# A change to a kernel

A Trainium2 kernel in Tile. Each change is traced through the code before it is run; then its result is given, and at the end why.

## The inputs

From the reference program:

~~~python
D_MODEL = 1024
BATCH = 1
SEQ = 128
DEPTH = 1
DEC_BATCH = 1
DEC_SEQ = 1024
PAST_LEN = 128
GRID_W = 64
MLA_HEADS = 8
Q_LORA = 384
KV_LORA = 256
QK_NOPE = 64
QK_ROPE = 32
V_DIM = 64
QK_SCALE = (QK_NOPE + QK_ROPE) ** -0.5
QBLK = 128
ROPE_BASE = 10000.0
HG_HEADS = 8
HG_DK = 64
HG_DV = 64
CHUNK = 16
D_FF = 2816
EPS = 1e-6
N_MOD = 9
MLA_W = MLA_HEADS * V_DIM
HG_KW = HG_HEADS * HG_DK
HG_W = HG_HEADS * HG_DV
IN_SPLITS = (Q_LORA, KV_LORA, QK_ROPE, HG_KW, HG_KW, HG_KW, HG_W, HG_W, D_MODEL, D_MODEL)
D_IN = Q_LORA + KV_LORA + QK_ROPE + 3 * HG_KW + 2 * HG_W + 2 * D_MODEL
kernel_name = "hybrid_mla_hgrn2_prefix_dit_step"
_drawn_inputs = setup_inputs
def setup_inputs(seed: int = 0) -> dict:
    key = jax.random.key(seed)
    ks = list(jax.random.split(key, 32))
    D = D_MODEL
    def nrm(shape, s=1.0):
        return s * jax.random.normal(ks.pop(), shape, jnp.float32)
    def gain(shape):
        return 1.0 + nrm(shape, 0.1)
    return {
        "x_prompt": nrm((BATCH, SEQ, D)),
        "x_sample": nrm((DEC_BATCH, DEC_SEQ, D)),
        "cache_ckv": nrm((DEC_BATCH, DEPTH, PAST_LEN, KV_LORA)),
        "cache_krope": nrm((DEC_BATCH, DEPTH, PAST_LEN, QK_ROPE)),
        "state_hgrn": nrm((DEC_BATCH, DEPTH, 2, HG_HEADS, HG_DK, HG_DV), 0.5),
        "c": nrm((DEC_BATCH, D)),
        "c_ctx": nrm((D,)),
        "w_ada": nrm((DEPTH, D, N_MOD * D), 0.5 * D ** -0.5),
        "b_ada": nrm((DEPTH, N_MOD * D), 0.01),
        "norm_g": gain((DEPTH, 3, D)),
        "ffn1_w1": nrm((DEPTH, D, D_FF), D ** -0.5),
        "ffn1_w3": nrm((DEPTH, D, D_FF), D ** -0.5),
        "ffn1_w2": nrm((DEPTH, D_FF, D), D_FF ** -0.5),
        "ffn2_w1": nrm((DEPTH, D, D_FF), D ** -0.5),
        "ffn2_w3": nrm((DEPTH, D, D_FF), D ** -0.5),
        "ffn2_w2": nrm((DEPTH, D_FF, D), D_FF ** -0.5),
        "w_in": nrm((DEPTH, D, D_IN), D ** -0.5),
        "q_norm_g": gain((DEPTH, Q_LORA)),
        "w_qb": nrm((DEPTH, Q_LORA, MLA_HEADS * (QK_NOPE + QK_ROPE)), Q_LORA ** -0.5),
        "kv_norm_g": gain((DEPTH, KV_LORA)),
        "w_kvb": nrm((DEPTH, KV_LORA, MLA_HEADS * (QK_NOPE + V_DIM)), KV_LORA ** -0.5),
        "w_up_attn": nrm((DEPTH, MLA_W, D), MLA_W ** -0.5),
        "hg_gamma": nrm((2, DEPTH + 1, HG_KW), 0.5),
        "hg_norm_g": gain((DEPTH, HG_DV)),
        "w_up_rec": nrm((DEPTH, HG_W, D), HG_W ** -0.5),
        "w_out": nrm((DEPTH, D, D), D ** -0.5),
        "final_g": gain((D,)),
    }
def setup_inputs(seed=0):
    import zlib
    import numpy as np
    out = dict(_drawn_inputs(seed))
    spreads = {}
    factors = {'cache_ckv': 8.0,
     'cache_krope': 8.0,
     'state_hgrn': 8.0,
     'b_ada': 2.716,
     'q_norm_g': 8.0,
     'w_qb': 2.747,
     'hg_norm_g': 5.551}
    for name, (base, spread) in spreads.items():
        noise = np.random.default_rng([zlib.crc32(name.encode()), seed]).standard_normal(out[name].shape)
        drawn = base * np.exp(spread * noise) if base else spread * noise
        out[name] = __import__('jax').numpy.asarray(drawn.astype(out[name].dtype))
    for name, factor in factors.items():
        out[name] = (out[name] * factor).astype(out[name].dtype)
    return out
~~~

## The kernel

This version passes the check below. Parts that the changes do not touch are left out, as marked.

~~~python
from contextlib import ExitStack
from itertools import chain
import concourse.bass as bass
import concourse.tile as tile
from concourse import mybir
from concourse.bass import ts
F32 = mybir.dt.float32
F32R = mybir.dt.float32r
U8 = mybir.dt.uint8
AF = mybir.ActivationFunctionType
ALU = mybir.AluOpType
AX = mybir.AxisListType
PSUM = bass.MemoryType.PSUM
DRAM = bass.MemoryType.DRAM
P = 128
D = 1024
KT = D // P
TL = 1024
TC = 128
T = TL + TC
TW = T + 4
CW = 384
NCH = T // CW
FF = 2816
NF = FF // P
# ... lines 26 to 31 stand in the diff
    lo, hi = c * CW, (c + 1) * CW
    r = []
    if lo < TL:
        r.append((lo, min(hi, TL), 0))
    if hi > TL:
        r.append((max(lo, TL), hi, 1))
    return r
def weave(gens):
    gens = list(gens)
    while gens:
        for g in list(gens):
            try:
                yield next(g)
            except StopIteration:
                gens.remove(g)
class Trunk:
# ... lines 48 to 53 stand in the diff
            self.wp = st.enter_context(tc.tile_pool(name="wp", bufs=1))
            self.tp = st.enter_context(tc.tile_pool(name="tp", bufs=25))
            self.dp = st.enter_context(tc.tile_pool(name="dp", bufs=1, space=DRAM))
            self.consts()
            self.xs = self.dp.tile([KT, P, T], F32, name="xs")
            self.modt = self.cp.tile([P, 9, KT, 2], F32, name="modt")
            self.gs = self.cp.tile([P, 3, KT, 2], F32, name="gs")
            with ExitStack() as s1:
                self.ffn_pools(s1)
                self.x = []
                for k in range(KT):
# ... lines 65 to 84 stand in the diff
                self.ffn_pools(s1)
                self.ffn(1, 8, 3)
    def new_rs(self):
        self.rs = self.tt(F32, "rs")
    def tt(self, dt, name):
        return self.tp.tile([P, TW], dt, tag="T", name=name)
    def consts(self):
        nc, cp, a = self.nc, self.cp, self.a
        self.cc = cp.tile([P, KT, 2], F32, name="cc")
# ... lines 94 to 99 left out
        mf = self.tt(F32, "maskf")[:, : 5 * P]
        nc.scalar.dma_start(mf, a["mask"])
        nc.vector.tensor_copy(self.mask.rearrange("p a b -> p (a b)"), mf)
        self.ones = cp.tile([P, P], F32, name="ones")
        nc.vector.memset(self.ones, 1.0 / D)
# ... lines 105 to 108 left out
        self.onesq = cp.tile([P, P], F32, name="onesq")
        nc.vector.memset(self.onesq, 1.0 / 384)
# ... lines 111 to 114 left out
        self.bada = self.vec[:, 0:72].rearrange("p (m k) -> p m k", m=9)
        self.ng = self.vec[:, 72:96].rearrange("p (m k) -> p m k", m=3)
        self.fg = self.vec[:, 96:104]
        self.qg = self.vec[:, 104:107]
# ... lines 119 to 121 left out
        mx = cp.tile([P, 8], F32, name="lbmx")
        e0 = cp.tile([P, 8], F32, name="lbe0")
        e1 = cp.tile([P, 8], F32, name="lbe1")
        nc.vector.tensor_tensor(mx, g0, g1, ALU.max)
        nc.vector.tensor_sub(e0, g0, mx)
        nc.vector.tensor_sub(e1, g1, mx)
        nc.scalar.activation(e0, e0, AF.Exp)
        nc.scalar.activation(e1, e1, AF.Exp)
        nc.vector.tensor_add(mx, e0, e1)
        nc.vector.reciprocal(mx, mx)
        self.lb = cp.tile([P, 8], F32, name="lb")
        self.lb1 = cp.tile([P, 8], F32, name="lb1")
        nc.vector.tensor_mul(self.lb, e0, mx)
        nc.vector.tensor_scalar(self.lb1, self.lb, -1.0, 1.0, ALU.mult, ALU.add)
        nc.vector.tensor_scalar(self.lb, self.lb, LB_MIN, None, ALU.max)
        self.sc = cp.tile([P, KT, 32], F32, name="sc")
        nc.vector.memset(self.sc, 0.0)
# ... lines 139 to 144 stand in the diff
        wh = self.wp.tile(shape, F32R, tag="wh", bufs=3, name="wh")
        self.nc.scalar.copy(wh, raw)
        wl = self.wp.tile(shape, F32R, tag="wl", bufs=3, name="wl")
        self.nc.gpsimd.tensor_sub(wl, raw, wh)
        return wh, wl
    def load_w(self, src, kt, m):
# ... lines 151 to 161 stand in the diff
                    ps[32 * g : 32 * g + 32, :],
                    self.sc[:, k, :],
                    w[:, 256 * g : 256 * g + 256],
                    start=(k == 0),
                    stop=(k == KT - 1),
                    tile_position=(0, 32 * g),
                    skip_group_check=True,
                )
            yield
        row = self.fp.tile([P, 256], F32, tag="rt", bufs=1, name="adar")
        nc.scalar.copy(row, ps)
        pt = self.pp.tile([P, 2, P], F32, tag="ps1", bufs=1, name="adat")
        for q in range(2):
            nc.tensor.transpose(pt[:, q, :], row[:, q * P : (q + 1) * P], self.ident)
        nc.vector.tensor_tensor(
            self.modt[:, m].rearrange("p (g q) j -> p q g j", q=2),
            pt.rearrange("p q (g r) -> p q g r", r=32)[:, :, :, 0:2],
# ... lines 179 to 184 stand in the diff
            nc.vector.scalar_tensor_tensor(
                self.gs[:, m // 3],
                self.modt[:, m],
                1.0,
                self.ng[:, m // 3].unsqueeze(2).to_broadcast([P, KT, 2]),
# ... lines 190 to 200 stand in the diff
            nc.vector.tensor_sub(self.xl[k][:, T : T + 2], sh, self.xh[k][:, T : T + 2])
    def lnexp(self):
        self.tc.keep_in_program_order(self.nc.scalar.preload_act_table_set("natural_log_exp_and_others"))
    def rstd(self, r, ps, w=CW):
        nc = self.nc
        t = self.fp.tile([P, CW], F32, tag="rt", bufs=1, name="rt")[:, :w]
        nc.scalar.activation(r, ps, AF.Ln, bias=self.epst)
        nc.scalar.activation(r, r, AF.Exp, scale=-0.5)
        nc.vector.scalar_tensor_tensor(t, ps, EPS, r, ALU.add, ALU.mult)
        nc.vector.scalar_tensor_tensor(t, t, -0.5, r, ALU.mult, ALU.mult)
        nc.vector.scalar_tensor_tensor(r, t, 1.5, r, ALU.add, ALU.mult)
    def stat(self, c, k):
# ... lines 213 to 219 stand in the diff
            nc.scalar.activation(sq, xv, AF.Square)
        if k:
            nc.gpsimd.tensor_add(acc, acc, sq)
# ... lines 223 to 229 stand in the diff
        nc = self.nc
        for lo, hi, s in segs(c):
            g = self.gs[:, i, k, s : s + 1]
            xv, hv = self.x[k][:, lo:hi], self.xh[k][:, lo:hi]
            nc.scalar.activation(hv, xv, AF.Identity, scale=g)
            nc.vector.scalar_tensor_tensor(self.xl[k][:, lo:hi], xv, g, hv, ALU.mult, ALU.subtract)
    def finish(self, c):
        nc = self.nc
        cs = slice(c * CW, (c + 1) * CW)
        for k in range(KT):
            t = self.fp.tile([P, CW], F32, tag="sl", bufs=3, name="nt")
            nc.vector.scalar_tensor_tensor(
                t, self.x[k][:, cs], self.fg[:, k : k + 1], self.rs[:, cs], ALU.mult, ALU.mult
            )
            nc.sync.dma_start(self.o["yT"][k][:, cs], t)
    def mm3(self, ps, terms, start=True, stop=True):
        nc = self.nc
        n = len(terms)
        for i, (wh, wl, xh, xl) in enumerate(terms):
            nc.tensor.matmul(ps, wh, xh, start=start and i == 0, stop=False)
            nc.tensor.matmul(ps, wh, xl, start=False, stop=False)
            nc.tensor.matmul(ps, wl, xh, start=False, stop=stop and i == n - 1)
    def dense(self, w, c, tag, bufs, m=P):
        g = self.dense_g(w, c, tag, bufs, m)
        while True:
            try:
                next(g)
            except StopIteration as e:
                return e.value
    def dense_g(self, w, c, tag, bufs, m=P):
        wh, wl = w
        n = CW + (2 if c == NCH - 1 else 0)
        ps = self.pp.tile([m, n], F32, tag=tag, bufs=bufs, name=tag)
        cs = slice(c * CW, c * CW + n)
        terms = [(wh[:, k], wl[:, k], self.xh[k][:, cs], self.xl[k][:, cs]) for k in range(KT)]
# ... lines 265 to 270 stand in the diff
        return ps
    def ffn_up(self, l, f):
# ... lines 273 to 282 stand in the diff
            for lo, hi, g in segs(c):
                v = s[:, lo - c * CW : hi - c * CW]
                nc.scalar.activation(v, v, AF.Silu, bias=self.bias[:, g : g + 1])
            sl[c] = s
        self.tick()
        w = self.load_w(self.a["w13"][l, f, 1], KT, P)
        for c in ORDER:
            cs = slice(c * CW, (c + 1) * CW)
            ps = self.dense(w, c, "up", 3)
            hf = self.fp.tile([P, CW], F32, tag="hf", bufs=2, name="hf")
            nc.vector.tensor_mul(hf, ps[:, :CW], self.rs[:, cs])
            for lo, hi, g in segs(c):
                v = slice(lo - c * CW, hi - c * CW)
                nc.vector.scalar_tensor_tensor(
                    hf[:, v], hf[:, v], self.bias[:, g : g + 1], sl[c][:, v], ALU.add, ALU.mult
                )
            nc.scalar.copy(hh[:, cs], hf)
            nc.gpsimd.tensor_sub(hl[:, cs], hf, hh[:, cs])
        self.tick()
        return hh, hl
    def tick(self):
        for _ in range(self.rate):
            next(self.bg, None)
    def down(self, ws, hs, gm, c, m, tag="dn", bufs=3):
        nc = self.nc
        cs = slice(c * CW, (c + 1) * CW)
        ps = self.pp.tile([P, CW], F32, tag=tag, bufs=bufs, name=tag)
        self.mm3(ps, [(wh, wl, hh[:, cs], hl[:, cs]) for (wh, wl), (hh, hl) in zip(ws, hs)])
        for lo, hi, s in segs(c):
            nc.vector.scalar_tensor_tensor(
                self.x[m][:, lo:hi],
                ps[:, lo - c * CW : hi - c * CW],
                self.modt[:, gm, m, s : s + 1],
                self.x[m][:, lo:hi],
                ALU.mult,
                ALU.add,
            )
    def down_group(self, w2, fs, hs, gm):
        ws = [self.load_w(w2[f], 1, D) for f in fs]
        for m in range(KT):
            for c in ORDER:
                self.down([(wh[:, 0, ts(m, P)], wl[:, 0, ts(m, P)]) for wh, wl in ws], hs, gm, c, m)
    def down_last(self, w2, fs, hs, gm, nxt):
        nc, n = self.nc, len(fs)
        if nxt < 3:
            self.new_h(nxt)
        self.new_rs()
        src = w2[fs[0] : fs[0] + n].rearrange("f p o d -> p (f o) d")
        if nxt < 3:
            for m in range(KT):
                wh, wl = self.load_w(src[:, :, ts(m, P)], n, P)
                for c in ORDER:
                    self.down([(wh[:, i], wl[:, i]) for i in range(n)], hs, gm, c, m)
                    self.split(c, m, nxt)
                for c in ORDER:
# ... lines 338 to 345 stand in the diff
                for m in range(KT):
                    self.down([(wh[:, 0, ts(m, P)], wl[:, 0, ts(m, P)]) for wh, wl in ws], hs, gm, c, m)
                    self.stat(c, m)
# ... lines 349 to 355 stand in the diff
            pend.append((f, self.ffn_up(l, f)))
            if f % 2 and f < NF - 1 and len(pend) > 2:
                fs, hs = zip(*pend[:2])
                self.down_group(w2, fs, hs, gm)
                pend = pend[2:]
        if hold == 2:
            fs, hs = zip(*pend[:2])
            self.down_group(w2, fs, hs, gm)
            pend = pend[2:]
        fs, hs = zip(*pend)
        self.down_last(w2, fs, hs, gm, nxt)
    def mixer(self):
        nc, tc = self.nc, self.tc
        dram = lambda n, sh: self.dp.tile(sh, F32, name=n)
        self.sg = dram("sgates", [2, KT, P, T])
        self.orec = dram("orec", [4, P, T])
        self.oat = dram("oat", [4, P, T])
# ... lines 373 to 378 stand in the diff
            self.pp = st.enter_context(tc.tile_pool(name="pp", bufs=1, space=PSUM, reuse_waits="tile"))
            self.attn()
        with ExitStack() as st:
            self.ffn_pools(st)
            self.merge()
    def proj(self, w, c, t=None, m=P):
        return self.scaled(self.dense(w, c, "mm", self.mmb, m), c, t, m)
    def proj_g(self, w, c):
        ps = yield from self.dense_g(w, c, "mm", self.mmb)
# ... lines 388 to 396 left out
        for lo, hi, g in segs(c):
# ... lines 398 to 400 left out
    def silu_to(self, out, t, s, c, off=0):
        for lo, hi, g in segs(c):
            v = slice(lo - c * CW, hi - c * CW)
            self.nc.vector.scalar_tensor_tensor(
                out[:, lo - off : hi - off], t[:, v], self.bias[:, g : g + 1], s[:, v], ALU.add, ALU.mult
            )
    def proj_f(self, i, h, out):
        nc = self.nc
        fs = out["f"] = self.tt(F32, "fs")
        nc.vector.memset(fs[64:P, 0:1], 1.0)
        w = self.load_w(self.a["w_in"][i], KT, P)
        for c in ORDER:
# ... lines 413 to 419 left out
    def proj_q(self, i, out):
        q = out["q"] = self.tt(F32, "q")
        w = self.load_w(self.a["w_in"][i], KT, P)
        for c in ORDER:
# ... lines 424 to 426 left out
    def proj_v(self, i, out):
        nc = self.nc
        V = out["V"] = self.tt(F32, "V")
        w = self.load_w(self.a["w_in"][i], KT, P)
        for c in ORDER:
            t = yield from self.proj_g(w, c)
            for lo, hi, g in segs(c):
                v = t[:, lo - c * CW : hi - c * CW]
                nc.vector.tensor_scalar(v, v, self.bias[:, g : g + 1], None, ALU.add)
            pt = self.pp.tile([P, CW], F32, tag="sm", bufs=3, name="vt")
            for j in range(3):
                nc.tensor.transpose(pt[:, ts(j, P)], t[:, ts(j, P)], self.ident)
            nc.scalar.copy(V[:, c * CW : (c + 1) * CW], pt)
            yield
    def proj_gate(self, i, p, oT):
        nc = self.nc
        w = self.load_w(self.a["w_in"][i], KT, P)
        sq = self.tt(F32, "osq")[:, :T]
# ... lines 445 to 463 left out
    def hgrn(self):
# ... lines 465 to 480 left out
        heads = [{} for _ in range(H)]
# ... lines 482 to 489 left out
        for _ in chain(*feed(0)):
# ... lines 491 to 509 left out
        for _ in self.scan_pre(d, ORDER[0]):
# ... lines 511 to 530 left out
        for _ in self.proj_gate(19, 3, oT):
            pass
    def tmp(self, n, bufs=1, sh=(P, CW)):
        return self.fp.tile(list(sh), F32, tag=n, bufs=bufs, name=n)
    def scan_pre(self, d, b):
        nc = self.nc
        fs, q, QP, hh = d["f"], d["q"], d["QP"], d["h"] % 2
# ... lines 538 to 582 left out
    def scan_lev(self, d, b):
        nc = self.nc
        V, QP, hh, Gall = d["V"], d["QP"], d["h"] % 2, d["Gall"]
# ... lines 586 to 588 left out
        if b == ORDER[0]:
            d["dS"] = self.fp.tile([P, 9, 64], F32, tag="dS", bufs=1, name="dS")
            S = d["S"] = self.fp.tile([P, 8, 64], F32, tag="S", bufs=1, name="S")
# ... lines 592 to 641 left out
        pt = self.pp.tile([P, 3, P], F32, tag="sm", bufs=3, name="kt")
# ... lines 643 to 647 left out
        pd = self.pp.tile([P, 3, P], F32, tag="sm", bufs=3, name="dS")
# ... lines 649 to 652 left out
    def scan_out(self, d):
        nc = self.nc
        h, V, QP, Gall, S, dS = d["h"], d["V"], d["QP"], d["Gall"], d["S"], d["dS"]
# ... lines 656 to 663 left out
        for b in ORDER:
            po = self.pp.tile([P, 3, P], F32, tag="sm", bufs=3, name="po")
            for j in range(3):
                t = 3 * b + j
                nc.tensor.matmul(
                    po[r, j], V[:, t * P + off : t * P + off + 64], d["As"][b][:, j], start=True, stop=(t == 8)
                )
                if t < 8:
                    nc.tensor.matmul(po[r, j], S[:, t], QP[:, ts(t, P)], start=False, stop=True)
            nc.scalar.copy(d["o"][r, b * CW : (b + 1) * CW], po[r].rearrange("p a b -> p (a b)"))
            yield
    def rec_norm(self, c, oT, sq):
        nc = self.nc
        cs = slice(c * CW, (c + 1) * CW)
        ps = self.pp.tile([P, CW], F32, tag="sm", bufs=3, name="ops")
        nc.tensor.matmul(ps, self.onesb, sq[:, cs], start=True, stop=True)
        self.rstd(sq[:, cs], ps)
        nc.vector.scalar_tensor_tensor(oT[:, cs], oT[:, cs], self.hg, sq[:, cs], ALU.mult, ALU.mult)
    def attn(self):
# ... lines 683 to 687 left out
        ck = [(f32(f"ckh{i}", [P, T], F32R), f32(f"ckl{i}", [P, T], F32R)) for i in range(2)]
        ckc = f32("ckc", [P, 2, P])
        ktc = [f32(f"ktc{i}", [96, P]) for i in range(4)]
        with tc.tile_pool(name="np", bufs=1, reuse_waits="tile") as self.fp:
            rope = self.tt(F32, "rope")[:, :TL]
            nc.sync.dma_start(rope, a["rope"])
            krf = self.fp.tile([96, 2, P], F32, name="krf")
            cst = self.fp.tile([P, T], F32, tag="nt", bufs=2, name="cst")[:, : 2 * P]
            cst = cst.rearrange("p (a b) -> p a b", a=2)
            nc.sync.dma_start(cst, a["ckvT"])
            krs = [f32("krh", [P, T], F32R), f32("krl", [P, T], F32R)]
# ... lines 699 to 701 left out
            nc.vector.tensor_copy(krs[0][R, TL:T], krf[R, 0])
            nc.vector.tensor_sub(krs[1][R, TL:T], krf[R, 0], krs[0][R, TL:T])
            for i in range(2):
                nc.scalar.copy(ck[i][0][:, TL:T], cst[:, i])
                nc.gpsimd.tensor_sub(ck[i][1][:, TL:T], cst[:, i], ck[i][0][:, TL:T])
            def put_k(i, c, t):
                for lo, hi, g in segs(c):
                    v = t[:, lo - c * CW : hi - c * CW]
                    if g:
                        nc.vector.tensor_copy(ckc[:, i], v)
                    else:
                        nc.scalar.copy(ck[i][0][:, lo:hi], v)
                        nc.gpsimd.tensor_sub(ck[i][1][:, lo:hi], v, ck[i][0][:, lo:hi])
            def put_q(i, c, t):
                cs = slice(c * CW, (c + 1) * CW)
                nc.scalar.copy(qn[i][0][:, cs], t)
                nc.gpsimd.tensor_sub(qn[i][1][:, cs], t, qn[i][0][:, cs])
            units = chain(
                self.normed(39, 2, self.onesk, self.kg, put_k),
                self.rope_key(rope, krs, krf, ktc),
            )
            prev = iter(())
            for u in units:
                next(u)
# ... lines 726 to 732 stand in the diff
            nc.sync.dma_start(self.o["ckv"], ckc)
            nc.sync.dma_start(self.o["kr"], krf[R, 1])
            KT_ = [(self.tt(F32R, f"kth{i}"), self.tt(F32R, f"ktl{i}")) for i in range(4)]
# ... lines 736 to 756 stand in the diff
        def keys(p):
            m = 2 * p % 4
            return self.keys(p, ck, ckc, KT_[m : m + 2], ktc[m : m + 2])
        queries = lambda h: self.queries(h, qn, rope, Q[h % 2], qc)
# ... lines 761 to 767 stand in the diff
        for h in range(H):
            p = h // 2
            last = h == H - 1
# ... lines 771 to 788 stand in the diff
        while self.pend:
            self.av()
    def normed(self, i0, n, ones, gain, put):
        nc = self.nc
        ws = [self.load_w(self.a["w_in"][i0 + i], KT, P) for i in range(n)]
        bias = {}
        def unit(c):
            tt = self.fp.tile([P, T], F32, tag="nt", bufs=2, name="nt")
            sq = self.fp.tile([P, 2, CW], F32, tag="nsq", bufs=2, name="nsq")
            for i in range(n):
                t = tt[:, ts(i, CW)]
                self.proj(ws[i], c, t)
                if c == NCH - 1:
                    bias[i] = self.bias
                for lo, hi, g in segs(c):
                    v = t[:, lo - c * CW : hi - c * CW]
                    nc.vector.tensor_scalar(v, v, bias[i][:, g : g + 1], None, ALU.add)
                nc.scalar.activation(sq[:, min(i, 1)], t, AF.Square)
                if i:
                    nc.gpsimd.tensor_add(sq[:, 0], sq[:, 0], sq[:, 1])
            yield
            ps = self.pp.tile([P, CW], F32, tag="mx", bufs=2, name="nps")
            nc.tensor.matmul(ps, ones, sq[:, 0], start=True, stop=True)
            r = sq[:, 1]
            self.rstd(r, ps)
            for i in range(n):
                t = tt[:, ts(i, CW)]
                nc.vector.scalar_tensor_tensor(t, t, gain[:, i : i + 1], r, ALU.mult, ALU.mult)
                put(i, c, t)
            yield
        return [unit(c) for c in ORDER]
    def rope_key(self, rope, krs, krf, ktc):
        nc = self.nc
        A, R = slice(0, 64), slice(64, 96)
        w = self.load_w(self.a["w_kr"], KT, 64)
        bias = {}
        def unit(c):
            t = self.proj(w, c, self.fp.tile([64, CW], F32, tag="krt", bufs=1, name="krt"), 64)
            if c == NCH - 1:
                bias[0] = self.bias
            for lo, hi, g in segs(c):
                v = t[:, lo - c * CW : hi - c * CW]
                nc.vector.tensor_scalar(v, v, bias[0][A, g : g + 1], None, ALU.add)
                if g:
                    nc.vector.tensor_copy(krf[R, 1], v[0:32])
                    for i in range(4):
                        nc.vector.tensor_copy(ktc[i][R], v[0:32])
                    continue
                u = self.kp.tile([P, 2, CW], F32, tag="u", bufs=2, name="u")[R, :, : hi - lo]
                nc.vector.tensor_mul(u[:, 0], v[0:32], rope[0:32, lo:hi])
                nc.vector.tensor_mul(u[:, 1], v[32:64], rope[32:64, lo:hi])
                nc.vector.tensor_add(u[:, 0], u[:, 0], u[:, 1])
                nc.scalar.copy(krs[0][R, lo:hi], u[:, 0])
                nc.gpsimd.tensor_sub(krs[1][R, lo:hi], u[:, 0], krs[0][R, lo:hi])
            yield
        return [unit(c) for c in ORDER]
    def preload(self):
        nc = self.nc
        for k in (4, 5, 6, 7, 0, 1, 2):
            th, tl = self.mo[k] = self.tt(F32R, "oh"), self.tt(F32R, "ol")
            src = self.oat[k] if k < 4 else self.orec[k - 4]
            for c in range(NCH):
                cs = slice(c * CW, (c + 1) * CW)
                raw = self.fp.tile([P, CW], F32, tag="vt", bufs=2, name="oraw")
                nc.sync.dma_start(raw, src[:, cs])
                nc.scalar.copy(th[:, cs], raw)
                nc.vector.tensor_sub(tl[:, cs], raw, th[:, cs])
                yield
    def put_oat(self, h, r, cs, ob):
        nc = self.nc
        if h < 6:
            nc.sync.dma_start(self.oat[h // 2][r, cs], ob)
            return
        if self.mo[3] is None:
            self.mo[3] = self.tt(F32R, "oh"), self.tt(F32R, "ol")
# ... lines 864 to 882 stand in the diff
            nc.scalar.copy(V[c][:, :, 0:3:2], pv)
# ... lines 884 to 917 stand in the diff
        qc = self.fp.tile([96, P], F32, tag="qc", bufs=2, name="qc")
        qcs[h] = qc
        qh, ql = q
        pend = []
        def post():
            lo, hi, u = pend.pop(0)
            nc.scalar.copy(qh[R, lo:hi], u)
# ... lines 925 to 931 stand in the diff
                if g:
                    nc.scalar.activation(qc, ps[0:96, v], AF.Copy, scale=QKS)
                    continue
                nc.scalar.copy(qh[A, lo:hi], ps[A, v])
                nc.vector.tensor_sub(ql[A, lo:hi], ps[A, v], qh[A, lo:hi])
                u = self.kp.tile([P, 2, CW], F32, tag="u", bufs=2, name="u")[:, :, : hi - lo]
                nc.vector.tensor_mul(u[R, 0], ps[R, v], rope[R, lo:hi])
                nc.vector.tensor_mul(u[R, 1], ps[96:P, v], rope[96:P, lo:hi])
                nc.vector.tensor_add(u[R, 0], u[R, 0], u[R, 1])
                pend.append((lo, hi, u[R, 0]))
            if len(pend) > 1:
                post()
            yield
        while pend:
            post()
    def rowmax(self, q, kt, j):
        nc = self.nc
        mx = self.fp.tile([P, 4, 3], F32, tag="mx3", bufs=2, name="mx3")
        for qi in range(4):
            qs = ts(4 * j + qi, P)
            for c in range(NCH):
                ps = self.pp.tile([P, CW], F32, tag="mx", bufs=2, name="mps")
                nc.tensor.matmul(ps, q[0][0:96, qs], kt[0][0:96, ts(c, CW)], start=True, stop=True)
                nc.vector.tensor_reduce(mx[:, qi, c : c + 1], ps, AX.X, ALU.max)
            yield
        m4 = self.fp.tile([P, 4], F32, tag="m4", bufs=2, name="m4")
        nc.vector.tensor_reduce(m4, mx, AX.X, ALU.max)
        pt = self.pp.tile([1, 512], F32, tag="tr", bufs=1, name="mtr")
        for qi in range(4):
            nc.tensor.transpose(pt[:, ts(qi, P)], m4[:, qi : qi + 1], self.ident)
        nc.scalar.activation(q[0][96:97, ts(j, 512)], pt, AF.Copy, scale=-1.0)
        yield
    def av(self):
        nc = self.nc
        h, j, t, po, V, eh, el = self.pend.pop(0)
        o = h % 2
        v = V[t // 3][:, t % 3].rearrange("p a d -> p (a d)")
        wh, wl = v[:, 64 * o : 64 * o + P], v[:, 192 + 64 * o : 192 + 64 * o + P]
        nc.tensor.matmul(po, wh, eh, start=(t == 0), stop=False)
        nc.tensor.matmul(po, wl, eh, start=False, stop=False)
        nc.tensor.matmul(po, wh, el, start=False, stop=(t == 8))
# ... lines 973 to 979 left out
        nc.vector.scalar_tensor_tensor(ob[A], po[B], -1.0, r[A], ALU.mult, ALU.mult)
        nc.vector.tensor_mul(r[A], po[A], r[A])
        nc.vector.scalar_tensor_tensor(ob[A], ob[A], 2.0, r[A], ALU.add, ALU.mult)
        self.put_oat(h, A, ts(j, 512), ob[A])
    def block(self, h, j, q, kt, V):
        nc = self.nc
        qh, ql = q
        R = slice(0, 97)
        qs = ts(j, 512)
        po = self.pp.tile([P, 512], F32, tag="av", bufs=2, name="po")
        for t in range(9):
            ks = ts(t, P)
            ps = self.pp.tile([P, 512], F32, tag="mm", bufs=self.mmb, name="sps")
            nc.tensor.matmul(ps, kt[0][R, ks], qh[R, qs], start=True, stop=False)
            nc.tensor.matmul(ps, kt[1][R, ks], qh[R, qs], start=False, stop=False)
            nc.tensor.matmul(ps, kt[0][R, ks], ql[R, qs], start=False, stop=True)
            e = self.fp.tile([P, 512], F32, tag="e", bufs=2, name="e")
            nc.scalar.activation(e, ps, AF.Exp, scale=QKS)
            ehl = self.fp.tile([P, 1024], F32R, tag="ehl", bufs=4, name="ehl")
            eh, el = ehl[:, 0:512], ehl[:, 512:1024]
            nc.scalar.copy(eh, e)
            eng = nc.vector if t % 3 == 2 else nc.gpsimd
            eng.tensor_sub(el, e, eh)
            self.pend.append((h, j, t, po, V, eh, el))
            if len(self.pend) > 2:
                self.av()
            yield
    def head_ctx(self, h, qc, ktc, Vc):
        nc = self.nc
        r = slice(64 * (h % 2), 64 * (h % 2) + 64)
        ps = self.pp.tile([P, P], F32, tag="tr", bufs=1, name="sps")
        nc.tensor.matmul(ps, qc, ktc, start=True, stop=True)
        sm = lambda t: self.fp.tile([P, 1], F32, tag=t, bufs=1, name=t)
        nm, sums = sm("nm"), sm("sums")
        Pt = self.fp.tile([P, P], F32, tag="pc", bufs=1, name="pc")
        nc.vector.tensor_reduce(nm, ps, AX.X, ALU.max, negate=True)
        nc.scalar.activation(Pt, ps, AF.Exp, bias=nm, accum_out=sums)
# ... lines 1017 to 1019 left out
        pt = self.pp.tile([P, P], F32, tag="tr", bufs=1, name="ptc")
# ... lines 1021 to 1028 left out
    def merge(self):
        nc, a = self.nc, self.a
        hl = self.mo
# ... lines 1032 to 1036 left out
        def up(m):
            mh = self.fp.tile([P, T], F32R, tag="hh", bufs=4, name="mh")
            ml = self.fp.tile([P, T], F32R, tag="hl", bufs=4, name="ml")
            wh, wl = self.load_w(a["w_up"][m], KT, P)
# ... lines 1041 to 1046 left out
                    ps = self.pp.tile([P, CW], F32, tag="up", bufs=3, name="ups")
                    self.mm3(ps, [(wh[:, k], wl[:, k], hl[k][0][:, cs], hl[k][1][:, cs]) for k in range(4 * i, 4 * i + 4)])
                    t = self.fp.tile([P, CW], F32, tag="hf", bufs=2, name="mt")
# ... lines 1050 to 1065 left out
def layout(inp):
    import numpy as np
    f = lambda n: np.asarray(inp[n])
    tiles = lambda w: np.ascontiguousarray(
        w.reshape(w.shape[0] // P, P, -1, P).transpose(2, 1, 0, 3)
    )
# ... lines 1072 to 1096 left out
    qc, kvc, kr, hq, hff, hfb, hi, hgt, ga, gr = [wi[:, o[i] : o[i + 1]] for i in range(10)]
# ... lines 1098 to 1137 left out
    same = lambda b: s // b == t // b
# ... lines 1139 to 1171 left out
~~~

## The check

Each version is built for the chip and then run in the instruction-level simulator with its race detector on. The run must end, and the outputs must be finite and agree with the reference within bounds. A version can fail by a data race, a semaphore race, a deadlock, NaN or inf, wrong values, a read of memory that it has not written, or a refusal by the build. The simulator fills memory that was never written with NaN and refuses most reads of bytes that still belong to an earlier tile. Tile gives a tile its slot at its first write; tiles of one tag take their slots in the order in which the code first writes them, while other ready work may be reordered; a deadlock over slots is found when the kernel is built.

## Change 1, to the kernel above

~~~diff
--- before.py
+++ after.py
@@ -26,6 +26,7 @@
 ORDER = (2, 0, 1)
 H = 8
 EPS = 1e-6
+SIDE = (1, 2, 3, 4, 5, 6, 7, 8)
 QKS = 96.0 ** -0.5
 LB_MIN = 1e-8
 def segs(c):
@@ -48,6 +49,7 @@
     def __init__(self, tc, a, o):
         self.tc, self.nc, self.a, self.o = tc, tc.nc, a, o
     def run(self):
+        self.due = False
         nc, tc, a = self.nc, self.tc, self.a
         with ExitStack() as st:
             self.cp = st.enter_context(tc.tile_pool(name="cp", bufs=1))
@@ -65,20 +67,24 @@
                     t = self.tt(F32, f"x{k}")
                     nc.sync.dma_start(t[:, :T], a["xT"][k])
                     self.x.append(t)
-                for m in (0, 1):
-                    for _ in self.ada_steps(m, self.tp, "T", 25):
-                        pass
-                self.new_h(0)
                 self.new_rs()
+                for k in range(KT):
+                    for c in ORDER:
+                        self.stat(c, k)
                 for c in ORDER:
-                    for k in range(KT):
-                        self.stat(c, k)
                     self.stat_end(c)
-                for c in ORDER:
+                for _ in self.ada_pe(1, lambda k: self.tt(F32, "wada")):
+                    pass
+                self.w0 = self.load_w(a["w13"][0, 0, 0], KT, P)
+                for _ in self.ada_pe(0, lambda k: self.fp.tile([P, T], F32, tag=("hh", "hl")[k % 2], bufs=4, name="wada")):
+                    pass
+                self.alloc_h()
+                for c in range(NCH):
                     for k in range(KT):
                         self.split(c, k, 0)
-                self.bg = chain(*[self.ada_steps(m, self.fp, "adaw", 1) for m in range(2, 9)])
-                self.rate = 2
+                self.shift(0)
+                self.bg = chain(*[self.ada_dve(m) for m in range(2, 9)])
+                self.rate = 3
                 self.ffn(0, 2, 1)
             self.mixer()
             with ExitStack() as s1:
@@ -139,6 +145,7 @@
         nc.scalar.activation(self.sc[:, :, 0:2], self.cc, AF.Silu)
     def ffn_pools(self, st):
         tc = self.tc
+        self.st = "st", 1
         self.fp = st.enter_context(tc.tile_pool(name="fp", bufs=1, reuse_waits="tile"))
         self.pp = st.enter_context(tc.tile_pool(name="pp", bufs=1, space=PSUM, reuse_waits="tile"))
     def hl(self, raw, shape):
@@ -151,11 +158,11 @@
         raw = self.wp.tile([P, kt, m], F32, tag="raw", bufs=2, name="raw")
         self.nc.sync.dma_start(raw, src)
         return self.hl(raw, [P, kt, m])
-    def ada_steps(self, m, pool, tag, bufs):
+    def ada_pe(self, m, buf):
         nc, a = self.nc, self.a
         ps = self.pp.tile([P, 256], F32, tag="ps1", bufs=1, name="adap")
         for k in range(KT):
-            w = pool.tile([P, D], F32, tag=tag, bufs=bufs, name="wada")
+            w = buf(k)[:, :D]
             nc.sync.dma_start(w, a["w_ada"][k * P : (k + 1) * P, m * D : (m + 1) * D])
             for g in range(4):
                 nc.tensor.matmul(
@@ -179,6 +186,40 @@
             self.bada[:, m].rearrange("p (g q) -> p q g", q=2).unsqueeze(3).to_broadcast([P, 2, 4, 2]),
             ALU.add,
         )
+        self.ada_end(m)
+    def ada_dve(self, m):
+        nc, a = self.nc, self.a
+        HD = D // 2
+        for hf in range(2):
+            acc = self.fp.tile([P, 2, HD], F32, tag="adac", bufs=1, name="adac")
+            for k in range(KT):
+                w = self.fp.tile([P, HD], F32, tag="adaw", bufs=2, name="wada")
+                lo = m * D + hf * HD
+                nc.sync.dma_start(w, a["w_ada"][k * P : (k + 1) * P, lo : lo + HD])
+                for s in range(2):
+                    g = self.sc[:, k, s : s + 1]
+                    if k:
+                        nc.vector.scalar_tensor_tensor(acc[:, s], w, g, acc[:, s], ALU.mult, ALU.add)
+                    else:
+                        nc.vector.tensor_scalar(acc[:, s], w, g, None, ALU.mult)
+                yield
+            ps = self.pp.tile([P, 4, 2], F32, tag="ps1", bufs=1, name="adap")
+            for j in range(4):
+                for s in range(2):
+                    nc.tensor.matmul(ps[:, j, s : s + 1], acc[:, s, ts(j, P)], self.ones[:, 0:1], start=True, stop=True)
+            nc.vector.scalar_tensor_tensor(
+                self.modt[:, m, 4 * hf : 4 * hf + 4],
+                ps,
+                float(D),
+                self.bada[:, m, 4 * hf : 4 * hf + 4].unsqueeze(2).to_broadcast([P, 4, 2]),
+                ALU.mult,
+                ALU.add,
+            )
+            if hf:
+                self.ada_end(m)
+            yield
+    def ada_end(self, m):
+        nc = self.nc
         if m in (2, 8):
             nc.vector.tensor_scalar(self.modt[:, m], self.modt[:, m], 0.5, None, ALU.mult)
         if m % 3 == 1:
@@ -190,11 +231,14 @@
                 ALU.add,
                 ALU.mult,
             )
-        yield
+    def alloc_h(self):
+        hl = [(self.tt(F32R, f"xh{k}"), self.tt(F32R, f"xl{k}")) for k in range(KT)]
+        self.xh, self.xl = zip(*hl)
     def new_h(self, i):
-        nc = self.nc
-        self.xh = [self.tt(F32R, f"xh{k}") for k in range(KT)]
-        self.xl = [self.tt(F32R, f"xl{k}") for k in range(KT)]
+        self.alloc_h()
+        self.shift(i)
+    def shift(self, i):
+        nc = self.nc
         for k in range(KT):
             sh = self.modt[:, 3 * i, k, :]
             nc.vector.tensor_copy(self.xh[k][:, T : T + 2], sh)
@@ -213,7 +257,7 @@
         nc = self.nc
         cs = slice(c * CW, (c + 1) * CW)
         xv, acc = self.x[k][:, cs], self.rs[:, cs]
-        sq = acc if k == 0 else self.fp.tile([P, CW], F32, tag="sq", bufs=3, name="sq")
+        sq = acc if k == 0 else self.fp.tile([P, CW], F32, tag="sq", bufs=2, name="sq")
         if k % 4 == 3:
             nc.vector.tensor_mul(sq, xv, xv)
         else:
@@ -223,7 +267,7 @@
     def stat_end(self, c):
         if c == ORDER[0]:
             self.lnexp()
-        ps = self.pp.tile([P, CW], F32, tag="st", bufs=1, name="nps")
+        ps = self.pp.tile([P, CW], F32, tag=self.st[0], bufs=self.st[1], name="nps")
         self.nc.tensor.matmul(ps, self.ones, self.rs[:, c * CW : (c + 1) * CW], start=True, stop=True)
         self.rstd(self.rs[:, c * CW : (c + 1) * CW], ps)
     def split(self, c, k, i):
@@ -265,6 +309,10 @@
         self.mm3(ps, terms[:4], stop=False)
         yield
         self.mm3(ps, terms[4:], start=False)
+        if self.due:
+            self.due = False
+            for b in ORDER:
+                self.stat_end(b)
         if c == NCH - 1:
             self.bias = self.cp.tile([P, 2], F32, tag="bias", bufs=6, name="bias")
             self.nc.vector.tensor_copy(self.bias[:m], ps[:, CW : CW + 2])
@@ -273,10 +321,12 @@
         nc = self.nc
         hh = self.fp.tile([P, T], F32R, tag="hh", bufs=4, name="hh")
         hl = self.fp.tile([P, T], F32R, tag="hl", bufs=4, name="hl")
-        w = self.load_w(self.a["w13"][l, f, 0], KT, P)
+        start = l == 0 and f == 0
+        w = self.w0 if start else self.load_w(self.a["w13"][l, f, 0], KT, P)
         sl = {}
+        early = {c: self.dense(w, c, "up", 3) for c in range(NCH)} if start else {}
         for c in ORDER:
-            ps = self.dense(w, c, "up", 3)
+            ps = early[c] if start else self.dense(w, c, "up", 3)
             cs = slice(c * CW, (c + 1) * CW)
             s = self.fp.tile([P, CW], F32, tag="sl", bufs=3, name="sl")
             nc.vector.tensor_mul(s, ps[:, :CW], self.rs[:, cs])
@@ -338,8 +388,7 @@
                     self.stat(c, m)
                 if nxt == 1:
                     nc.sync.dma_start(self.xs[m], self.x[m][:, :T])
-            for c in ORDER:
-                self.stat_end(c)
+            self.due = True
         else:
             ws = [self.load_w(w2[f], 1, D) for f in fs]
             for c in ORDER:
@@ -349,7 +398,6 @@
                 self.stat_end(c)
                 self.finish(c)
     def ffn(self, l, gm, nxt):
-        self.rate = 2
         w2 = self.a["w2"][l]
         pend, hold = [], 4 if nxt < 3 else 2
         for f in range(NF):
@@ -373,6 +421,7 @@
         with ExitStack() as st:
             self.fp = st.enter_context(tc.tile_pool(name="hp", bufs=1, reuse_waits="tile"))
             self.pp = st.enter_context(tc.tile_pool(name="pp", bufs=1, space=PSUM, reuse_waits="tile"))
+            self.st = "sm", 3
             self.hgrn()
         with ExitStack() as st:
             self.kp = self.fp = st.enter_context(tc.tile_pool(name="kp", bufs=1, reuse_waits="tile"))
@@ -726,7 +775,9 @@
                 next(prev, None)
                 prev = u
             qn = [(self.tt(F32R, f"qnh{i}"), self.tt(F32R, f"qnl{i}")) for i in range(3)]
-            for u in self.normed(36, 3, self.onesq, self.qg, put_q):
+            qu = self.normed(36, 3, self.onesq, self.qg, put_q)
+            kv = self.load_kv0()
+            for u in qu:
                 next(u)
                 next(prev, None)
                 prev = u
@@ -736,21 +787,16 @@
             for i in range(4):
                 for v in range(2):
                     (nc.vector.tensor_copy if (i + v) % 2 else nc.scalar.copy)(KT_[i][v][R1, :T], krs[v][R1])
-            for _ in self.keys(0, ck, ckc, KT_[0:2], ktc[0:2]):
+            for _ in self.keys(0, ck, ckc, KT_[0:2], ktc[0:2], kv[0], ("mm", 3)):
                 pass
             next(prev, None)
         with tc.tile_pool(name="ap", bufs=1, reuse_waits="tile") as self.fp:
-            self.heads(qn, ck, ckc, KT_, ktc, rope)
-    def heads(self, qn, ck, ckc, KT_, ktc, rope):
+            self.heads(qn, ck, ckc, KT_, ktc, rope, kv[1])
+    def heads(self, qn, ck, ckc, KT_, ktc, rope, w0):
         nc = self.nc
         Q = [(self.tt(F32R, f"qh{i}"), self.tt(F32R, f"ql{i}")) for i in range(2)]
-        for _, ql in Q:
-            nc.gpsimd.memset(ql[96:97, :TL].bitcast(F32), 0.0)
         Vs = [[self.tt(F32R, f"V{i}{g}") for g in range(3)] for i in range(2)]
         Vs = [[t[:, :T].rearrange("p (t a d) -> p t a d", t=3, a=6) for t in v] for v in Vs]
-        for t in Vs[0] + Vs[1]:
-            nc.gpsimd.memset(t[:, :, 1].bitcast(F32), 1.0)
-            nc.gpsimd.memset(t[:, :, 4].bitcast(F32), 0.0)
         qc, vc = {}, {}
         kset = lambda h: KT_[h % 4]
         vset = lambda h: Vs[h // 2 % 2]
@@ -761,7 +807,17 @@
         values = lambda p: self.values(p, ck, ckc, Vs[p % 2], vc)
         rowmax = lambda h, j: self.rowmax(Q[h % 2], kset(h), j)
         ctx = lambda h: self.head_ctx(h, qc[h], ktc[h % 4], vc[h // 2])
-        for _ in chain(weave([queries(0), values(0)]), weave([rowmax(0, 0), queries(1)])):
+        mm = "mm", 3
+        q0, q1 = [self.queries(h, qn, rope, Q[h], qc, mm) for h in range(2)]
+        v0 = self.values(0, ck, ckc, Vs[0], vc, w0)
+        for _ in weave([q0, v0]):
+            pass
+        for _, ql in Q:
+            nc.vector.memset(ql[96:97, :TL].bitcast(F32), 0.0)
+        for t in Vs[0] + Vs[1]:
+            nc.gpsimd.memset(t[:, :, 1].bitcast(F32), 1.0)
+            nc.gpsimd.memset(t[:, :, 4].bitcast(F32), 0.0)
+        for _ in weave([rowmax(0, 0), q1]):
             pass
         self.pend, self.mo = [], [None] * 8
         pre = self.preload()
@@ -771,18 +827,19 @@
             odd = h % 2
             more = 2 * p + 2 < H
             side = [
-                [rowmax(h, 1)] + ([] if last or not h else [queries(h + 1)]),
-                ([] if last else [rowmax(h + 1, 0)])
-                + ([(values if odd else keys)(p + 1)] if more else [])
-                + [ctx(h)],
+                [] if last or not h else [queries(h + 1)],
+                ([(values if odd else keys)(p + 1)] if more else []) + [ctx(h)],
             ]
             for j in range(2):
+                rm = rowmax(h, 1) if not j else iter(()) if last else rowmax(h + 1, 0)
                 sd = weave(side[j])
-                for _ in self.block(h, j, Q[h % 2], kset(h), vset(h)):
-                    next(sd, None)
+                for t, _ in enumerate(self.block(h, j, Q[h % 2], kset(h), vset(h))):
+                    next(rm, None)
+                    if t in SIDE:
+                        next(sd, None)
                     if not more and (h, j) != (6, 0):
                         next(pre, None)
-                for _ in sd:
+                for _ in chain(rm, sd):
                     pass
         for _ in pre:
             pass
@@ -864,19 +921,32 @@
         th, tl = self.mo[3]
         nc.scalar.copy(th[r, cs], ob)
         nc.gpsimd.tensor_sub(tl[r, cs], ob, th[r, cs])
-    def values(self, p, ck, ckc, V, vc):
-        nc = self.nc
+    def load_kv(self, src):
         raw = self.wp.tile([P, 2, P], F32, tag="raw", bufs=2, name="raw")
-        nc.sync.dma_start(raw, self.a["w_v"][p])
-        wh, wl = self.hl(raw, [P, 2, P])
+        self.nc.sync.dma_start(raw, src)
+        return raw, *self.hl(raw, [P, 2, P])
+    def load_kv0(self):
+        nc, a = self.nc, self.a
+        kv = "p (v k m) -> p v k m"
+        raw = self.wp.tile([P, 512], F32, tag="raw", bufs=2, name="rkv").rearrange(kv, v=2, k=2)
+        for v, n in enumerate(("w_kn", "w_v")):
+            nc.sync.dma_start(raw[:, v], a[n][0])
+        t = self.wp.tile([P, 1024], F32R, tag="raw", bufs=2, name="wkv")
+        wh, wl = [t[:, ts(i, 512)].rearrange(kv, v=2, k=2) for i in range(2)]
+        nc.scalar.copy(wh, raw)
+        nc.gpsimd.tensor_sub(wl, raw, wh)
+        return [(raw[:, v], wh[:, v], wl[:, v]) for v in range(2)]
+    def values(self, p, ck, ckc, V, vc, w=None, tag=("mx", 2)):
+        nc = self.nc
+        raw, wh, wl = w or self.load_kv(self.a["w_v"][p])
         for c in range(NCH):
             cs = slice(c * CW, (c + 1) * CW)
-            ps = self.pp.tile([P, CW], F32, tag="mx", bufs=2, name="vps")
+            ps = self.pp.tile([P, CW], F32, tag=tag[0], bufs=tag[1], name="vps")
             self.mm3(ps, [(wh[:, i], wl[:, i], ck[i][0][:, cs], ck[i][1][:, cs]) for i in range(2)])
             vt = self.fp.tile([P, CW], F32, tag="vt", bufs=2, name="vt")
             nc.scalar.copy(vt, ps)
             yield
-            pt = self.pp.tile([P, CW], F32, tag="mx", bufs=2, name="vpt")
+            pt = self.pp.tile([P, CW], F32, tag=tag[0], bufs=tag[1], name="vpt")
             for i in range(3):
                 nc.tensor.transpose(pt[:, ts(i, P)], vt[:, ts(i, P)], self.ident)
             pv = pt.rearrange("p (t a d) -> p t a d", t=3, a=2)
@@ -884,34 +954,32 @@
             nc.vector.tensor_sub(V[c][:, :, 3:6:2], pv, V[c][:, :, 0:3:2])
             yield
         Vc = self.fp.tile([P, P], F32, tag="vc", bufs=2, name="vc")
-        ps = self.pp.tile([P, P], F32, tag="mx", bufs=2, name="vps")
+        ps = self.pp.tile([P, P], F32, tag=tag[0], bufs=tag[1], name="vps")
         for i in range(2):
             nc.tensor.matmul(ps, ckc[:, i], raw[:, i], start=(i == 0), stop=(i == 1))
         nc.scalar.copy(Vc, ps)
         vc[p] = Vc
         yield
-    def keys(self, p, ck, ckc, KT_, ktc):
-        nc = self.nc
-        raw = self.wp.tile([P, 2, P], F32, tag="raw", bufs=2, name="raw")
-        nc.sync.dma_start(raw, self.a["w_kn"][p])
-        wh, wl = self.hl(raw, [P, 2, P])
+    def keys(self, p, ck, ckc, KT_, ktc, w=None, tag=("mx", 2)):
+        nc = self.nc
+        raw, wh, wl = w or self.load_kv(self.a["w_kn"][p])
         A = slice(0, 64)
         for c in range(NCH):
             cs = slice(c * CW, (c + 1) * CW)
-            ps = self.pp.tile([P, CW], F32, tag="mx", bufs=2, name="kps")
+            ps = self.pp.tile([P, CW], F32, tag=tag[0], bufs=tag[1], name="kps")
             self.mm3(ps, [(wh[:, i], wl[:, i], ck[i][0][:, cs], ck[i][1][:, cs]) for i in range(2)])
             for i in range(2):
                 pv = ps[64 * i : 64 * i + 64]
                 nc.scalar.copy(KT_[i][0][A, cs], pv)
                 nc.vector.tensor_sub(KT_[i][1][A, cs], pv, KT_[i][0][A, cs])
             yield
-        ps = self.pp.tile([P, P], F32, tag="mx", bufs=2, name="kps")
+        ps = self.pp.tile([P, P], F32, tag=tag[0], bufs=tag[1], name="kps")
         for i in range(2):
             nc.tensor.matmul(ps, raw[:, i], ckc[:, i], start=(i == 0), stop=(i == 1))
         for i in range(2):
             nc.scalar.copy(ktc[i][A], ps[64 * i : 64 * i + 64])
         yield
-    def queries(self, h, qn, rope, q, qcs):
+    def queries(self, h, qn, rope, q, qcs, tag=("mx", 2)):
         nc = self.nc
         A, R = slice(0, 64), slice(64, 96)
         w = self.load_w(self.a["w_qb"][h], 3, P)
@@ -925,7 +993,7 @@
             nc.gpsimd.tensor_sub(ql[R, lo:hi], u, qh[R, lo:hi])
         for c in ORDER:
             cs = slice(c * CW, (c + 1) * CW)
-            ps = self.pp.tile([P, CW], F32, tag="mx", bufs=2, name="qps")
+            ps = self.pp.tile([P, CW], F32, tag=tag[0], bufs=tag[1], name="qps")
             self.mm3(ps, [(w[0][:, i], w[1][:, i], qn[i][0][:, cs], qn[i][1][:, cs]) for i in range(3)])
             for lo, hi, g in segs(c):
                 v = slice(lo - c * CW, hi - c * CW)
~~~

### Trace

1. Hunks in order.
- `SIDE`; `self.due = False`.
- `run`: k-major `stat`; `ada_pe(1)` weights on tag T, `ada_pe(0)` weights on `hh`/`hl`; `self.w0` preloaded (raw, wh, wl); `alloc_h`, `split`, `shift(0)`; `ada_dve` as background, rate 3.
- `self.st = "st", 1`; later `"sm", 3` for `hgrn`.
- `ada_pe`, new `ada_dve` (`adac`, `adaw`, PSUM `ps1`), `ada_end`; `alloc_h`/`shift`.
- `sq` bufs 3 to 2; `stat_end` tag.
- `dense_g` runs the deferred `stat_end`; `down_last` sets `due`.
- `ffn_up`: `early` on `up`. `ffn` loses `rate = 2`.
- `attn`: `load_kv0` (two `raw` tiles); `keys`, `values`, `queries` take `w` and tag `mm`.
- `heads`: memsets moved, one to VectorE; `rowmax` separated from `side`.

2. Start-up order. `split(c, k, 0)` reads `gs[:, 0]`, written by `ada_end(1)` inside `ada_pe(1)`. `shift(0)` reads `modt[:, 0]`, written by `ada_pe(0)`. Both are traced earlier. `sq` tiles are read at once by `tensor_add`, so two slots turn over. `hh` and `hl` each take 4 `wada` tiles, released after the ada matmuls. Tag T: mf (freed), x 8, rs 1, wada 8 (freed), xh/xl 16, giving 25 of 25; no wada reader depends on xh.

3. `early`: tiles for c = 0, 1, 2 take 3 of 3 `up` slots. `self.bias` is set at c = 2, before the `ORDER` loop reads it. Columns `T:T+2` come from `shift(0)`. `w0` holds one wh slot of 3 until f = 0, with no `load_w` between.

4. `ada_dve` pacing. Yields per m: 2 × (8 + 1) = 18. For m = 2..8 that is 126; ticks supply 22 × 2 × 3 = 132. m = 2 finishes at call 18, the end of f = 2; the first `down_group` is at f = 3 (`f % 2`, pend 4 > 2) and reads `modt[:, 2]` after it. Call 126 falls at the end of f = 20, before `down_last` needs m = 3, 4. `ada_end(m)` precedes the last yield, so m = 8 gets its 0.5.

5. `ada_dve` values. `out[i] = Σp acc[p, s, 128j+i] / D`, times `float(D)`, exact in powers of two. Feature = 128(4hf + j) + i. In `ada_pe`, `(g q)` gives k = 2g + q at column 256g + 128q + p = 128k + p: the same layout. Eight matmuls share one bank, each `start=True, stop=True`. The Trainium skill, "PSUM — Partial Sum Buffer", states that a first matmul clears only the written-bits, not data, so earlier columns survive, and nothing accumulates. The VectorE op has one PSUM input. FFN banks: ps1 1, st 1, up 3, dn 3 = 8, unchanged.

6. Deferred `stat_end`, first FFN. `due` fires in the first `dense_g` of `hgrn`, with `self.st = ("sm", 3)`, matching the other `sm` uses. It is traced before `return ps`, so `scaled` reads a finished `rs`. `rstd` takes `rt` from pool `hp`, where `rec_norm` already calls `rstd`. `lnexp` moves into `hgrn`; lines 413 to 419 (its activations) are left out. Under tag T, `rs` was live into the mixer before as well.

7. Deferred `stat_end`, after `merge`. The call into `down_last` lies in lines 1050 to 1065, left out. With `nxt < 3`, `due` fires in `ffn_up(1, 0)` at c = 2, after `ffn_pools` resets `self.st`; the first `rs` read, `tensor_mul(s, ps, self.rs)`, follows. The final `nxt == 3` path keeps its own `stat_end`.

8. `raw` slots in `attn` (bufs 2). `normed` is not a generator, so its three `load_w` calls run at once; each raw is freed after its wh/wl split. The wh slots (3) were held by ck weights 39, 40 and `w_kr`. The last `rope_key` unit has one yield, fully traced by `next(u)`, so all readers precede the qu loads, as before. Then `rkv` and `wkv` take both raw slots. Size: 1024 × 4 = 4096 bytes, equal to `[P, KT, P]` F32.

9. Question: does the query weight load block what frees those slots? Last readers: `rkv` by `matmul(ps, ckc[:, i], raw[:, i])` at the end of `values(0)`; `wkv` by `mm3` of `values(0)` at c = 2. `weave([q0, v0])` runs q0 first. `queries` opens with `load_w(w_qb[h], 3, P)`, a third raw tile, and traces its c = 2 `mm3` into an `mm` tile before the first yield. That matmul needs wh, which needs the raw DMA, which needs `rkv` or `wkv` released.

10. `mm` first-write order after `keys(0)`: A = qps(c2), B = vps(c0), C = qps(c0), D = vpt(c0), E = qps(c1), F = vps(c1), and so on. Tiles of one tag are first written in code order, so B follows A. B's first write, `matmul(ps, wh, xh)`, reads `wkv`; `wkv` cannot be released before B, F and vps(c2) complete; `rkv` waits on the final `vps` tile, also `mm`. Cycle: A needs raw slot, raw slot needs B through the last vps, B needs A written. The capacity gives the same result: A, C, E all wait on the query weights. `keys(0)` finishing frees neither tile, since both halves v = 0, 1 share each tile. The old code had raw of q0 and raw of `values(0)` in the two slots, q0's freed after its split; the change removes that slack. The cycle holds on every schedule and is a slot deadlock, found at build.

11. Is `load_w` in q0 traced earlier? `q0, q1 = [self.queries(...)]` only creates generators; the load is traced at the first `next`, after `load_kv0` in any case. The cycle stands.

12. `self.mmb` for `attn` is set in lines 683 to 687, left out; the literal `("mm", 3)` cannot be compared with it.

13. Moved memsets. `ql[96:97]` starts at partition 96 and is read only by `block`. V slots a = 1, 4 are disjoint from `0:3:2` (0, 2) and `3:6:2` (3, 5). For `Q[1]` and `Vs[1]` the memset is still the first write. All precede the first `block`.

14. Side loop. `rowmax` has 5 yields in 9 steps; `chain(rm, sd)` drains the rest before the next block. `rowmax(h + 1, 0)` at j = 1 reads `Q[(h+1) % 2]`, finished at j = 0, and keys finished at even h, j = 1. `rowmax(h, 1)` writes columns 512:1024 of row 96, apart from block j = 0. `tr` (bufs 1): `rowmax` takes and finishes it in its fifth step; `head_ctx` lines 1017 to 1019 and 1021 to 1028 are left out.

15. Weighing. Steps 2 to 8, 13 and 14 close on printed lines. The certain fault is the cycle of step 10 between the two `raw` slots and the `mm` order. A refusal over `mmb` or the action-table placement rests on unseen lines and ranks below. The forecast is a deadlock reported at build.

Verdict before the run: it deadlocks (chance of passing: 10 in 100).

### Result

The version deadlocked.

~~~text
DeadlockException: Deadlock detected!
Tile raw_15585 (needed by I-15586, InstDMACopy from kernel.py::159) is waiting for a slot of tag 'raw' (without tag= or offset=, a tile's tag is its name) of pool 'wp' (bufs=2); all of that tag's slots are held by rkv_15185, wkv_15188.
Tile vps_15677 (needed by I-15678, InstMatmult from kernel.py::293) is waiting for a slot of tag 'mx' of pool 'pp' (bufs=2); all of that tag's slots are held by vpt_15636, vpt_15671.
If the tiles on a line above must be live at the same time, raise bufs= for their tag or give some of them another tag.
  line 1227, in kernel: with tile.TileContext(nc) as tc:
~~~

## Trying a fix

`raw_15585` is the query load, `InstDMACopy` in `load_w`; `rkv_15185` and `wkv_15188` hold both `raw` slots until `values(0)` ends. `v0` gets no tag argument, so its PSUM tiles use `mx`, not the `mm` of step 10. `vpt_15636` and `vpt_15671` are the transposes of c = 0 and 1; `vps_15677`, six numbers later, is the c = 2 tile of `mm3`. The copies that free the two `vpt` tiles first-write `V[0]` and `V[1]`. All share tag `T` with `qh` and `ql` of `q0`, whose first writes the weave puts ahead and which need the query load. Moving the `Vs` memsets behind `weave([q0, v0])` set this off: formerly they first-wrote V earlier. A repair must first-write V before `Q[0]`. Running `v0` to its end first does so and keeps the moved memsets.

~~~diff
--- before.py
+++ after.py
@@ -811,5 +811,5 @@
         q0, q1 = [self.queries(h, qn, rope, Q[h], qc, mm) for h in range(2)]
         v0 = self.values(0, ck, ckc, Vs[0], vc, w0)
-        for _ in weave([q0, v0]):
+        for _ in chain(v0, q0):
             pass
         for _, ql in Q:
~~~

With `v0` first, its V tiles precede `qh` and `ql` in tag `T`, so each `vpt` drains and the two `mx` slots turn over. The last `vps` frees `rkv`, then the query load gets its slot. Tag `T` stays at 25: eight keys, six `qn`, `rope`, four Q, six V. No size or bank count changes. What remains is a second fault the deadlock hid, likely in left-out lines around the deferred `stat_end` or the `ctx` tiles. Chance of passing: 84 in 100.

The patched version passed the check.

The pass bears out the cure: the memset move and the prefetch stay; the alternation of `q0` with `v0` in code order is given up. It was not run on a chip. "until `values(0)` ends" is false for `wkv`, last read by the c = 2 `mm3`, so the query load need not await the last `vps`. "must" is too strong: freeing one `raw` slot early would also do. The forecast's second fault, guessed at left-out lines, did not appear.

## Why change 1 failed

The check's rule decides: tiles of one tag are first written in code order, so V waits for `qh` although no data passes between them. The message names no tile of tag `T`; this link is read from the printed code order, and the pass after the reordering bears it out. Two things protected these lines before: `queries(0)` and `values(0)` each took one `raw` slot, so the query load waited for nothing in `values`, and the memsets wrote V first. The change removed both.

On a chip. The build stops while the instructions are being ordered, so no program exists and nothing reaches a chip.

The trace in hindsight. The outcome came through a partly wrong cycle. Step 9 decided it: both `raw` holders and their last readers are right. Step 10 is false: "B = vps(c0)" on `mm` and "the final `vps` tile, also `mm`"; `v0` uses the default `("mx", 2)`, so in this weave only the three `qps` tiles use `mm`, and that tag blocks nothing in `values(0)`. Step 15 repeats it ("the `mm` order"), and its "Steps 2 to 8, 13 and 14 close on printed lines" is false too: steps 6, 7 and 14 themselves name lines that are left out. Step 1 is false in "`queries` take `w`"; `queries` gains only `tag`. It is also false in giving `values` tag `mm`, where the error of step 10 begins: no call passes `values` a tag, and only `keys(0)` and the first two `queries` get `mm`. Step 13 missed that moving the memsets puts `qh` ahead of V on tag T. Steps 6, 7, 12 and 14 rested on left-out lines; the patched version keeps that code and passed, which settles those doubts for the simulator.

To carry over. When weights are prefetched into every slot of a tag, find each holder's last reader and check that, for at least one holder, it can run without anything that waits for the next tile of that tag. Follow the tag each call really receives, defaults included, and the first-write order that a moved memset changes.
